# A change to a kernel

A Trainium2 kernel in Tile. Each change is traced through the code before it is run; then its result is given, and at the end why.

## The inputs

From the reference program:

~~~python
D_MODEL = 1024
BATCH = 1
SEQ = 256
DEPTH = 1
PLE_DIM = 256
D_CONF = D_MODEL // 2
D_SC = D_MODEL // 2
N_GROUPS_CONF = 8
N_GROUPS_SC = 8
CONF_KERNEL = 31
SC_KERNEL = 3
FFN_KERNEL = 3
D_FF = 2816
EPS = 1e-6
W_IN_COLS = 2 * D_CONF + 3 * D_SC + 2 * D_MODEL
HEAD_DIM = 64
SWA_Q_HEADS = 8
SWA_KV_HEADS = 2
SWA_GROUP = SWA_Q_HEADS // SWA_KV_HEADS
WINDOW = 128
DIFF_HEADS = 4
DIFF_V_DIM = 2 * HEAD_DIM
SWA_WIDTH = SWA_Q_HEADS * HEAD_DIM
DIFF_WIDTH = DIFF_HEADS * DIFF_V_DIM
MIX_WIDTH = SWA_WIDTH + DIFF_WIDTH
QA_COLS = SWA_Q_HEADS * HEAD_DIM
KA_COLS = SWA_KV_HEADS * HEAD_DIM
VA_COLS = SWA_KV_HEADS * HEAD_DIM
QB_COLS = DIFF_HEADS * 2 * HEAD_DIM
KB_COLS = DIFF_HEADS * 2 * HEAD_DIM
VB_COLS = DIFF_HEADS * DIFF_V_DIM
IN_COLS = QA_COLS + KA_COLS + VA_COLS + QB_COLS + KB_COLS + VB_COLS
Q_BLOCK = 128
D_FF_2 = 4 * D_MODEL
CONV_WIDTH = 3
_drawn_inputs = setup_inputs
def setup_inputs(seed=0):
    out = dict(first_inputs(seed))
    for name, value in second_inputs(seed + 1).items():
        if name != "x":
            out[name + "_2"] = value
    return out
def setup_inputs(seed=0):
    import zlib
    import numpy as np
    out = dict(_drawn_inputs(seed))
    spreads = {}
    factors = {'b_gate': 8.0,
     'ln_a_b': 4.768,
     'conv_f_b': 4.076,
     'g_ple': 5.335,
     'diff_lq1_2': 6.161,
     'diff_lk1_2': 5.218,
     'conv_b_2': 3.421,
     'diff_lq2_2': 64.0,
     'diff_lk2_2': 64.0}
    for name, (base, spread) in spreads.items():
        noise = np.random.default_rng([zlib.crc32(name.encode()), seed]).standard_normal(out[name].shape)
        drawn = base * np.exp(spread * noise) if base else spread * noise
        out[name] = __import__('jax').numpy.asarray(drawn.astype(out[name].dtype))
    for name, factor in factors.items():
        out[name] = (out[name] * factor).astype(out[name].dtype)
    return out
~~~

## The kernel

This version passes the check below. Parts that the changes do not touch are left out, as marked.

~~~python
import heapq
import math
from contextlib import ExitStack
import numpy as np
import concourse.bass as bass
import concourse.tile as tile
from concourse import mybir
from concourse._compat import with_exitstack
from concourse.masks import make_identity
F32 = mybir.dt.float32
F32R = mybir.dt.float32r
AF = mybir.ActivationFunctionType
ALU = mybir.AluOpType
AX = mybir.AxisListType
P = 128
T = 256
DM = 1024
EPS = 1e-6
NEG = -1.0e37
LAMBDA_INIT = 0.8 - 0.6 * math.exp(0.0)
GROUP = 8
def _alibi(n):
    def pow2(m):
        start = 2.0 ** (-8.0 / m)
        return [start ** (i + 1) for i in range(m)]
    if math.log2(n).is_integer():
        s = pow2(n)
    else:
        c = 2 ** int(math.floor(math.log2(n)))
        s = pow2(c) + pow2(2 * c)[0::2][: n - c]
    return [float(v) for v in np.array(sorted(s, reverse=True), dtype=np.float32)]
SLOPES = _alibi(12)
QA_PERM = [h * 64 + d for c in range(4) for h in (c, c + 4) for d in range(64)]
LAG1, LAG2 = 3, 5
def _blocks(name, ms, ks):
    return [(name, k, m) for k in ks for m in ms]
def _order():
# ... lines 38 to 46 left out
    for n, nk in (("w_ple", 2), ("w_b_out", 4), ("w_a_out", 4), ("w_o", 8)):
        for j in range(0, 8, 2):
            o[n, j] = _blocks(n, (j,), range(nk)) + _blocks(n, (j + 1,), range(nk))
            if n == "w_o" and j == 2:
                o[n, 0] = _blocks(n, range(4), r8)
                del o[n, 2]
    def ffn(up, down, n, lag, first, whole):
        o[up, 0] = _blocks(up, [m for j in range(first) for m in (j, n + j)], r8)
        for j in range(first, n):
            o[up, j] = _blocks(up, (j,), r8) + _blocks(up, (n + j,), r8)
            if j >= lag:
                o[down, j - lag] = _blocks(down, r8, (j - lag,))
        for k in range(n - lag, n):
            o[down, k] = _blocks(down, r8, (k,))
# ... lines 61 to 74 left out
ORDER = _order()
# ... lines 76 to 93 left out
GROUPS = _groups()
NBLK = sum(len(g) for g in GROUPS)
VECS = [
# ... lines 97 to 103 left out
VOFF = {}
# ... lines 105 to 108 left out
NV = _o
def _dist():
    q = np.arange(P)[:, None]
    k = np.arange(P)[None, :]
    diag = np.where(q >= k, q - k, -NEG).astype(np.float32)
    prev = (q + P - k).astype(np.float32)
    prev_w = np.where(q + P - k < 128, prev, -NEG).astype(np.float32)
    return np.ascontiguousarray(
        np.stack([np.concatenate([diag, prev_w, diag], 1), np.concatenate([diag, prev, diag], 1)], 1)
    )
ACT_SETS = (AF.Sigmoid, AF.Silu, AF.Gelu_apprx_tanh, AF.Exp)
LOG = []
def MARK(plan, key):
    LOG.append(("mark", str(key), plan.now, plan.clock["dve"], plan.clock["act"]))
class Plan:
    def __init__(self):
        self.clock = dict.fromkeys(("pe", "dve", "act", "pool", "dma"), 0.0)
        self.written, self.read = {}, {}
        self.now, self.heap, self.waiting, self.n, self.busy = 0.0, [], [], 0, False
        self.fill = {"dve": [], "act": []}
        self.table = None
    def at(self, tiles):
        return max([self.written.get(t.tensor.name, 0.0) for t in tiles], default=0.0)
    def op(self, eng, cost, outs, ins):
# ... lines 133 to 149 left out
    def spawn(self, gen):
        try:
            y = next(gen)
        except StopIteration:
            return
        if callable(y):
            self.waiting.append((y, gen))
        elif isinstance(y, str):
            self.fill[y].append(gen)
        else:
            self.n += 1
            at = self.now + y if isinstance(y, (int, float)) else self.at(y) - 0.15
            heapq.heappush(self.heap, (at, self.n, gen))
    def _ready(self):
        moved = True
        while moved:
            moved = False
            for i, (c, g) in enumerate(self.waiting):
                if c():
                    del self.waiting[i]
                    self.spawn(g)
                    moved = True
                    break
    def _idle(self, limit):
        for e, gens in self.fill.items():
            if gens and self.clock[e] < limit:
                return e
        return None
    def work(self, until=0.0):
        if self.busy:
            return
        self.busy = True
        self._ready()
        while True:
            limit = max(self.now, until)
            if self.heap and self.heap[0][0] <= limit:
                at, _, g = heapq.heappop(self.heap)
                self.now = max(self.now, at)
                self.spawn(g)
            else:
                e = self._idle(limit + 0.1)
                if e is None:
                    break
                self.now = max(self.now, min(until, self.clock[e]))
                self.spawn(self.fill[e].pop(0))
            self._ready()
        self.busy = False
    def until(self, cond):
        self.busy = True
        self._ready()
        while not cond():
            e = self._idle(self.heap[0][0] if self.heap else math.inf)
            if e is None:
                at, _, g = heapq.heappop(self.heap)
                self.now = max(self.now, at)
                self.spawn(g)
            else:
                self.now = max(self.now, self.clock[e])
                self.spawn(self.fill[e].pop(0))
            self._ready()
        self.busy = False
class Engine:
    def __init__(self, plan, name, eng):
        self.plan, self.name, self.eng = plan, name, eng
    def __getattr__(self, op):
        f = getattr(self.eng, op)
        def call(*args, **kw):
            r = f(*args, **kw)
            out = kw["out"] if "out" in kw else args[0]
            outs = [out] + [kw[k] for k in ("accum_out",) if k in kw]
            rest = list(args[0 if "out" in kw else 1 :]) + [kw[k] for k in kw if k not in ("out", "accum_out")]
            ins = [a for a in rest if hasattr(a, "tensor")]
            self.plan.op(self.name, self.cost(op, out, ins, args, kw), outs, ins)
            return r
        return call
# ... lines 225 to 254 left out
def block_kernel(ctx: ExitStack, tc: tile.TileContext, w, xT, pT, vec, dist, gpost, out):
    nc = tc.nc
    plan = Plan()
    V, S, G, TE, D = (
# ... lines 259 to 263 left out
    cpool = ctx.enter_context(tc.tile_pool(name="cpool", bufs=1))
    wpool = ctx.enter_context(tc.tile_pool(name="wpool", bufs=3))
    ap = ctx.enter_context(tc.tile_pool(name="ap", bufs=1))
    ps = ctx.enter_context(tc.tile_pool(name="ps", bufs=8, space=bass.MemoryType.PSUM))
    ctx.enter_context(tc.manual_schedule())
    uid = [0]
    def nm(s):
        uid[0] += 1
        return f"{s}{uid[0]}"
    class Bank:
        def __init__(self):
            self.t = ps.tile([P, 512], F32, tag="ps", name=nm("ps"))
            self.open = False
        def __getitem__(self, k):
            return self.t[k]
        def half(self, i):
            return self.t[:, i * T : (i + 1) * T]
        def pair(self):
            return self.t.rearrange("p (a t) -> p a t", a=2)
        def first(self):
            r = not self.open
            self.open = True
            return r
    NC = 79
    def cf():
        return ap.tile([P, T], F32, tag="c", name=nm("cf"), bufs=NC)
    def cr():
        return ap.tile([P, T], F32R, tag="c", name=nm("cr"), bufs=NC)
    def pair():
        return ap.tile([P, 2, T], F32, tag="pair", name=nm("pair"), bufs=10)
    def small(n, tag="small", bufs=12):
        return ap.tile([P, n], F32, tag=tag, name=nm(tag), bufs=bufs)
    raw, split = {}, {}
    offs = [0]
    for g in GROUPS:
        offs.append(offs[-1] + len(g))
    nload, nsplit, pos = [0], [0], [0, 0]
    LEAD, HL = 4, 6
    pool_lo = [0]
    def ring(tag, i, bufs, dtype):
        t = wpool.tile([P, GROUP * P], dtype, tag=tag, name=f"{tag}{i}", bufs=bufs)
        names[tag, i] = t.tensor.name
        old = names.pop((tag, i - bufs), None)
        plan.read[t.tensor.name] = plan.read.get(old, 0.0)
        return t
    names = {}
    POOL_LO, PL1, PL2, LIVE = 8, 0, 0, 4
    def load_to(g):
        while nload[0] <= min(g, len(GROUPS) - 1):
            i = nload[0]
            n = len(GROUPS[i])
            t = ring("raw", i, 4, F32)
            src = w[offs[i] * P * P : offs[i + 1] * P * P].rearrange("(p f) -> p f", p=P)
            D.dma_start(out=t[:, : n * P], in_=src)
            raw[i] = t
            nload[0] += 1
    def split_task(i):
# ... lines 321 to 323 left out
        hi = ring("hi", i, HL, F32R)
        S.copy(hi[:, :n], t[:, :n])
        yield [hi]
        lo = ring("lo", i, HL, F32R)
        e = G if pool_lo[0] and i % 8 < pool_lo[0] else V
        e.tensor_tensor(lo[:, :n], t[:, :n], hi[:, :n].bitcast(F32), op=ALU.subtract)
        split[i] = (hi, lo)
        if i >= 4:
            load_to(i + 4)
    def split_to(g):
        while nsplit[0] <= min(g, len(GROUPS) - 1):
            load_to(nsplit[0])
            plan.spawn(split_task(nsplit[0]))
            nsplit[0] += 1
    def block(b, n=1):
        g, i = pos
        if i == 0:
            split_to(g + LEAD)
            if g not in split:
                plan.until(lambda: g in split)
        assert GROUPS[g][i] == b, (GROUPS[g][i], b)
        hi, lo = split[g]
        r = (hi[:, i * P : (i + n) * P], lo[:, i * P : (i + n) * P])
        i += n
        if i == len(GROUPS[g]):
            split.pop(g)
            g, i = g + 1, 0
        pos[0], pos[1] = g, i
        return r
    def mmul(o, lhsT, rhs, first, last, cost=None):
        TE.matmul(o, lhsT=lhsT, rhs=rhs, start=first, stop=last, skip_group_check=True)
    def run(key, dst, xs, lastk, hook=None):
        MARK(plan, key)
        for n, b in enumerate(ORDER[key]):
            _, k, m = b
            if hook:
                hook(n, k)
            if xs[k] is None:
                plan.until(lambda: xs[k] is not None)
            wh, wl = block(b)
            xh, xl = xs[k]
            plan.work(plan.at((wh, wl, xh, xl)))
            bank, i = dst[m]
            o = bank.half(i)
            mmul(o, wh, xh, bank.first(), False)
            mmul(o, wh, xl, False, False)
            mmul(o, wl, xh, False, k == lastk)
    vt = cpool.tile([P, NV], F32, name="vt")
    gm = cpool.tile([P, 8], F32, name="gm")
    x = [cf() for _ in range(8)]
    D.dma_start(out=gm, in_=vec[:, VOFF["g_mix"] : VOFF["g_mix"] + 8])
    D.dma_start(out=x[0], in_=xT[0])
    load_to(2)
    D.dma_start(out=x[1], in_=xT[1])
    load_to(3)
    ident = cpool.tile([P, P], F32, name="ident")
    make_identity(nc, ident)
    ones = cpool.tile([P, P], F32, name="ones")
    G.memset(ones, 1.0)
    ones512 = cpool.tile([P, P], F32, name="ones512")
    G.memset(ones512, 1.0 / 512)
    means = {}
    for d in (1024, 512, 128):
        m = cpool.tile([P, 1], F32, name=f"mean{d}")
        G.memset(m, 1.0 / d)
        means[d] = m
    mh = cpool.tile([P, 8], F32, name="mh")
    G.memset(mh, -0.5)
    dt = cpool.tile([P, 2, 3 * P], F32, name="dt")
    def preload(func):
        S.activation(small(1, "pre", 1), mh[:, :1], func)
    pt = [None, None]
    def vec1(name, i):
        return vt[:, VOFF[name] + i : VOFF[name] + i + 1]
    def split_task2(src, store, i):
        hi, lo = cr(), cr()
        S.copy(hi, src)
        yield [hi]
        V.tensor_tensor(lo, src, hi.bitcast(F32), op=ALU.subtract)
        store[i] = hi, lo
    def lo_scaled(src, hi, scale, store, i, s=None):
        yield [hi]
        lo = cr()
        V.scalar_tensor_tensor(lo, src, scale, hi.bitcast(F32), op0=ALU.mult, op1=ALU.subtract)
        store[i] = hi, lo
        if s is not None:
            plan.spawn(s.later(src))
    class Sum:
        def __init__(self, n, eng=None):
            self.acc, self.left, self.eng = None, n, eng or G
        def add(self, t):
            if self.acc is None:
                self.acc = t
            else:
                n = cf()
                self.eng.tensor_tensor(n, self.acc, t, op=ALU.add)
                self.acc = n
            self.left -= 1
        def square(self, src, **kw):
            t = cf()
            S.activation(t, src, AF.Square, **kw)
            self.add(t)
        def later(self, src, **kw):
            yield "act"
            self.square(src, **kw)
        def done(self):
            return self.left == 0
        def mean(self, q, d, col=0):
            for h in range(2):
                TE.matmul(
                    q[:, col + h : col + h + 1], lhsT=self.acc[:, h * P : (h + 1) * P], rhs=means[d],
                    start=True, stop=True,
                )
    def rstd(src, n, add=None):
        v = small(n)
        V.tensor_scalar(v, src, EPS, None, op0=ALU.add)
        r = small(n)
        G.tensor_tensor(r, v, mh[:, :n], op=ALU.pow)
        return r
    def spread_mm(q, r2):
        for h in range(2):
            TE.matmul(
                q[:, h * P : (h + 1) * P], lhsT=r2[:, h : h + 1].to_broadcast([P, P]), rhs=ident,
                start=True, stop=True,
            )
    def norm_task(s, d, box, keep=True):
        yield s.done
        yield [s.acc]
        q = Bank()
        s.mean(q, d)
        yield [q.t]
        r = rstd(q[:, :2], 2)
        yield [r]
        spread_mm(q[:, T:], r)
        if keep:
            yield [q.t]
            o = cf()
            S.copy(o, q[:, T:])
            box[0] = o
        else:
            box[0] = q[:, T:]
    def need(box):
        if box[0] is None:
            plan.until(lambda: box[0] is not None)
        return box[0]
    def bc2(r):
        return r.unsqueeze(1).to_broadcast([P, 2, T])
    def evac_pair(q, r):
        u = pair()
        V.tensor_tensor(u, q.pair(), bc2(r), op=ALU.mult)
        return u
    s1, r1 = Sum(8), [None]
    xs = [None] * 8
    def take_x(c):
        hi, lo = cr(), cr()
        S.activation(hi, x[c], AF.Identity, scale=gm[:, c : c + 1])
        V.scalar_tensor_tensor(lo, x[c], gm[:, c : c + 1], hi.bitcast(F32), op0=ALU.mult, op1=ALU.subtract)
        xs[c] = (hi, lo)
        s1.square(x[c])
    plan.spawn(norm_task(s1, DM, r1))
    xn = [None] * 8
    def xn_task():
        yield lambda: r1[0] is not None
        yield [r1[0]]
        ts, hs = [], []
        for c in range(9):
            if c < 8:
                t = cf()
                V.scalar_tensor_tensor(t, x[c], gm[:, c : c + 1], r1[0], op0=ALU.mult, op1=ALU.mult)
                hi = cr()
                S.copy(hi, t)
                ts.append(t)
                hs.append(hi)
# ... lines 497 to 504 left out
    for g, cs in ((0, (2,)), (1, (3,)), (2, (4, 5)), (3, (6, 7))):
# ... lines 506 to 512 left out
    D.dma_start(out=vt, in_=vec)
    qs = [Bank() for _ in range(4)]
    def hook_a(n, k):
        if n % 8 in (2, 6):
            c = 2 * k + 2 + (n % 8 == 6)
            if c < 8:
                take_x(c)
# ... lines 520 to 523 left out
    D.dma_start(out=dt, in_=dist)
    for c in range(2):
        t = cf()
        D.dma_start(out=t, in_=pT[c])
        pt[c] = t
    def pt_task():
        yield 40.0
        for c in range(2):
            plan.spawn(split_task2(pt[c], pt, c))
    plan.spawn(pt_task())
    acc = [None] * 4
    lastconv = [False]
    def conv_task():
        r = need(r1)
        yield [qs[0].t]
        sg = []
        for c in range(4):
            t = cf()
            V.tensor_tensor(t, qs[c].half(1), r, op=ALU.mult)
            S.activation(t, t, AF.Sigmoid)
            sg.append(t)
        av = []
        for c in range(4):
            yield [sg[c]]
            V.tensor_tensor(sg[c], sg[c], r, op=ALU.mult)
            o = qs[c // 2].half(c % 2)
            V.tensor_tensor(o, qs[c].half(0), sg[c], op=ALU.mult)
            av.append(o)
        del sg
        for c in range(4):
            t = cf()
            S.activation(t, av[c], AF.Identity, scale=vec1("conv_a_w", 30 * 4 + c), bias=vec1("conv_a_b", c))
            acc[c] = t
        yield [acc[0]]
        for k in range(29, -1, -1):
            s = 30 - k
            for c in range(4):
                V.scalar_tensor_tensor(
                    acc[c][:, s:], av[c][:, : T - s], vec1("conv_a_w", k * 4 + c), acc[c][:, s:],
                    op0=ALU.mult, op1=ALU.add,
                )
                yield "dve"
        lastconv[0] = True
        pool_lo[0] = 0
    pool_lo[0] = POOL_LO
    plan.spawn(conv_task())
    gates = [None] * 16
    def gate_task(c, q):
        yield [q.t]
        if c < 4:
            u = evac_pair(q, need(r1))
            yield [u]
        for i in range(2):
            g = cf()
            S.activation(g, u[:, i, :] if c < 4 else q.half(i), AF.Sigmoid, bias=vec1("b_gate", c + i))
            gates[c + i] = g
    for c in range(0, 16, 2):
        q = Bank()
        run(("gate", c), {20 + c: (q, 0), 21 + c: (q, 1)}, xs if c < 4 else xn, 7)
        plan.spawn(gate_task(c, q))
    def conv3_first(src, wn, n, j, bn):
        t = cf()
        if bn is None:
            S.activation(t, src, AF.Identity, scale=vec1(wn, 2 * n + j))
        else:
            S.activation(t, src, AF.Identity, scale=vec1(wn, 2 * n + j), bias=vec1(bn, j))
        return t
    def conv3_rest(t, src, wn, n, j):
        for k in (1, 0):
            s = 2 - k
            V.scalar_tensor_tensor(
                t[:, s:], src[:, : T - s], vec1(wn, k * n + j), t[:, s:], op0=ALU.mult, op1=ALU.add
            )
    shl = [None] * 4
    def sc_task(c, q, qb):
        yield [q.t]
        m = cf()
        S.copy(m, q.half(1))
        yield [m]
        V.tensor_tensor(m, q.half(0), m, op=ALU.mult)
# ... lines 604 to 607 left out
        V.tensor_tensor(t, qb.half(0), t, op=ALU.mult)
        yield [t]
        hi, lo = cr(), cr()
        S.copy(hi, t)
        yield [hi]
        V.tensor_tensor(lo, t, hi.bitcast(F32), op=ALU.subtract)
        shl[c] = hi, lo
    ahl = [None] * 4
    def ln_task():
        yield lambda: lastconv[0]
        s = Sum(4, V)
        for c in range(4):
            s.add(acc[c])
        yield [s.acc]
        q = Bank()
        TE.matmul(q[:, :T], lhsT=ones512, rhs=s.acc, start=True, stop=True)
        yield [q.t]
        sv = Sum(4, V)
        ts = []
        for c in range(4):
            V.tensor_tensor(acc[c], acc[c], q[:, :T], op=ALU.subtract)
            t = cf()
            S.activation(t, acc[c], AF.Square)
            ts.append(t)
        for t in ts:
            sv.add(t)
        preload(AF.Silu)
        rl = [None]
        plan.spawn(norm_task(sv, 512, rl, False))
        yield lambda: rl[0] is not None
        yield [rl[0]]
        for c in range(4):
            V.tensor_tensor(acc[c], acc[c], rl[0], op=ALU.mult)
            S.activation(acc[c], acc[c], AF.Silu, scale=vec1("ln_a_g", c), bias=vec1("ln_a_b", c))
        for c in range(4):
            yield [acc[c]]
            plan.spawn(split_task2(acc[c], ahl, c))
    yb = [None] * 8
    def yb_task(j, q):
        yield [q.t]
        for i in range(2):
            t = cf()
            V.tensor_tensor(t, q.half(i), gates[8 + j + i], op=ALU.mult)
            yb[j + i] = t
# ... lines 652 to 657 left out
    def yp_task(j, q):
        yield [q.t]
        for i in range(2):
            t = cf()
            S.copy(t, q.half(i))
            yp[j + i] = t
    for j in range(0, 8, 2):
# ... lines 665 to 672 left out
    def mix_task(j, q):
        yield [q.t]
        for i in range(2):
            t = cf()
            V.tensor_tensor(t, q.half(i), gates[j + i], op=ALU.mult)
            V.tensor_tensor(t, t, yb[j + i], op=ALU.add)
            plan.spawn(split_task2(t, mix, j + i))
    for j in range(0, 8, 2):
        q = Bank()
        run(("w_a_out", j), {j: (q, 0), j + 1: (q, 1)}, ahl, 3)
        plan.spawn(mix_task(j, q))
    s2, r2 = Sum(8), [None]
    h2 = [None] * 8
    def res_task(j, q, s, h, g):
        yield [q.t]
        for i in range(2):
            t = cf()
            V.tensor_tensor(t, q.half(i), x[j + i], op=ALU.add)
            x[j + i] = t
            hi = cr()
            S.activation(hi, t, AF.Identity, scale=vec1(g, j + i))
            plan.spawn(lo_scaled(t, hi, vec1(g, j + i), h, j + i, s))
    plan.spawn(norm_task(s2, DM, r2))
    qs = [Bank(), Bank()]
    run(("w_o", 0), {m: (qs[m // 2], m % 2) for m in range(4)}, mix, 7)
    plan.spawn(res_task(0, qs[0], s2, h2, "g_ffn"))
    plan.spawn(res_task(2, qs[1], s2, h2, "g_ffn"))
    del qs
    for j in (4, 6):
        q = Bank()
        run(("w_o", j), {j: (q, 0), j + 1: (q, 1)}, mix, 7)
        plan.spawn(res_task(j, q, s2, h2, "g_ffn"))
    def ffn_first(up, first, n, h, evac, r):
        qs = [Bank() for _ in range(first)]
        dst = {}
        for j in range(first):
            dst[j], dst[n + j] = (qs[j], 0), (qs[j], 1)
        run((up, 0), dst, h, 7)
        need(r)
        for j in range(first):
            plan.spawn(evac(j, qs[j]))
    f = [None] * 22
    def f1_task(j, q):
        yield [q.t]
        u = evac_pair(q, r2[0])
        yield [u]
        c = conv3_first(u[:, 0, :], "conv_f_w", 22, j, "conv_f_b")
        yield [c]
        conv3_rest(c, u[:, 0, :], "conv_f_w", 22, j)
        yield [c]
        S.activation(c, c, AF.Gelu_apprx_tanh)
        yield [c]
        V.tensor_tensor(c, c, u[:, 1, :], op=ALU.mult)
        yield [c]
        hi, lo = cr(), cr()
        S.copy(hi, c)
        yield [hi]
        V.tensor_tensor(lo, c, hi.bitcast(F32), op=ALU.subtract)
        f[j] = hi, lo
    ffn_first("w_up", 2, 22, h2, f1_task, r2)
    down = [Bank() for _ in range(4)]
    ddst = {m: (down[m // 2], m % 2) for m in range(8)}
    for j in range(2, 22):
        q = Bank()
        run(("w_up", j), {j: (q, 0), 22 + j: (q, 1)}, h2, 7)
        plan.spawn(f1_task(j, q))
        if j >= LAG1:
            run(("w_down", j - LAG1), ddst, f, 21)
    for k in range(22 - LAG1, 22):
        run(("w_down", k), ddst, f, 21)
    pool_lo[0] = PL1
    s3, r3 = Sum(8), [None]
    h3 = [None] * 8
    plan.spawn(norm_task(s3, DM, r3))
    for j in range(0, 8, 2):
        plan.spawn(res_task(j, down[j // 2], s3, h3, "g_ple"))
    del down, ddst
    nsink = small(8, "nsink", 1)
    V.tensor_scalar(nsink, vt[:, VOFF["swa_sinks_2"] : VOFF["swa_sinks_2"] + 8], -1.0, None, op0=ALU.mult)
    gfp = small(8, "gfp", 1)
    V.tensor_tensor(
        gfp, vt[:, VOFF["g_final"] : VOFF["g_final"] + 8],
        vt[:, VOFF["attn_pre_g_2"] : VOFF["attn_pre_g_2"] + 8], op=ALU.mult,
    )
    gsq = ap.tile([P, 8, 2], F32, tag="gsq", name="gsq", bufs=1)
    V.memset(gsq, 1.0 / DM)
    for i in range(2):
        V.tensor_tensor(
            gsq[:, :, 1], gsq[:, :, 1], vt[:, VOFF["g_final"] : VOFF["g_final"] + 8], op=ALU.mult
        )
    q45, n45 = Bank(), [0]
    h4 = [None] * 8
    def ple_task(j, q):
        yield [q.t]
        u = evac_pair(q, r3[0])
        yield [u]
        ts = []
        for i in range(2):
            t = cf()
            S.activation(t, u[:, i, :], AF.Sigmoid)
            ts.append(t)
        if j == 6:
            preload(AF.Exp)
        hs = []
        for i in range(2):
            t = ts[i]
            yield [t]
            V.tensor_tensor(t, t, yp[j + i], op=ALU.mult)
            V.tensor_tensor(t, t, x[j + i], op=ALU.add)
            x[j + i] = t
            hi = cr()
            S.activation(hi, t, AF.Identity, scale=gfp[:, j + i : j + i + 1])
            hs.append(hi)
        for i in range(2):
            yield [hs[i]]
            lo = cr()
            V.scalar_tensor_tensor(
                lo, ts[i], gfp[:, j + i : j + i + 1], hs[i].bitcast(F32), op0=ALU.mult, op1=ALU.subtract
            )
            h4[j + i] = hs[i], lo
        for i in range(2):
            sq = cf()
            S.activation(sq, ts[i], AF.Square)
            yield [sq]
            n45[0] += 1
            for b in range(2):
                mmul(
                    q45[:, 2 * b : 2 * b + 2], sq[:, b * P : (b + 1) * P], gsq[:, j + i, :],
                    q45.first(), n45[0] == 8,
                )
    qs = [Bank(), Bank()]
    run(("w_ple_gate", 0), {m: (qs[m // 2], m % 2) for m in range(4)}, h3, 7)
    need(r3)
    plan.spawn(ple_task(0, qs[0]))
    plan.spawn(ple_task(2, qs[1]))
    del qs
    for j in (4, 6):
        q = Bank()
        run(("w_ple_gate", j), {j: (q, 0), j + 1: (q, 1)}, h3, 7)
        plan.spawn(ple_task(j, q))
    rqp = pair()
    r45 = small(2, "r45", 1)
    rx, rdone, vdone = [None], [False], [False]
    def r45_task():
        yield lambda: n45[0] == 8
        q = q45
        ms = q[:, :4].rearrange("p (b i) -> p i b", i=2)
        yield [q.t]
        r4 = rstd(ms[:, 0, :], 2)
        yield [r4]
        t = small(2)
        V.tensor_tensor(t, ms[:, 1, :], r4, op=ALU.mult)
        V.tensor_tensor(t, t, r4, op=ALU.mult)
        r5 = rstd(t, 2)
        spread_mm(q[:, T:], r4)
        yield [r5]
        V.tensor_tensor(r45, r4, r5, op=ALU.mult)
# ... lines 830 to 847 left out
    def sc_tile(tag, bufs):
        return ap.tile([P, 3 * P], F32, tag=tag, name=nm(tag), bufs=bufs)
    live = [0]
    def softmax_task(qt, kt, p0, d, slope, sink, box):
        yield [qt, kt]
        yield lambda: live[0] < 6
# ... lines 854 to 881 left out
    def qk_evac(q, r, out_):
        yield lambda: rdone[0]
        yield [q.t, rqp]
        u = pair()
        V.tensor_tensor(u, q.pair(), r, op=ALU.mult)
        out_(u)
    def o1(u):
        qa[0], ka[0] = u[:, 0, :], u[:, 1, :]
    def o2(u):
        qa[1], qa[2] = u[:, 0, :], u[:, 1, :]
# ... lines 892 to 898 left out
    def qc_task(q):
        yield lambda: rdone[0]
        yield [q.t, rqp]
        t = cf()
        V.tensor_tensor(t, q.half(0), rqp[:, 0, :], op=ALU.mult)
        qa[3] = t
# ... lines 905 to 911 left out
        box = []
# ... lines 913 to 921 left out
    def swa_task():
# ... lines 923 to 929 left out
        for g in range(2):
            pts = []
            for b in range(3):
# ... lines 933 to 936 left out
                t = ap.tile([P, 512], F32, tag="pT", name=nm("pT"), bufs=4)
                S.copy(t, z.t)
                pts.append(t)
                del z
            for c in range(4):
                pw[g][c] = None
# ... lines 943 to 946 left out
            yield [pts[0]]
            TE.matmul(o0, lhsT=va0, rhs=pts[0], start=True, stop=True)
            yield [pts[1]]
            TE.matmul(o1, lhsT=va0, rhs=pts[1], start=True, stop=False)
            yield [pts[2]]
            TE.matmul(o1, lhsT=va1, rhs=pts[2], start=False, stop=True)
        red = cf()
        for b in range(2):
            yield [yo[b].t]
            sq = ap.tile([P, 512], F32, tag="pT", name=nm("pT"), bufs=4)
            S.activation(sq, yo[b].t, AF.Square)
            yield [sq]
            V.tensor_reduce(
                red[:, b * P : (b + 1) * P], sq.rearrange("p (c t) -> p t c", c=4), axis=AX.X, op=ALU.add
            )
        yield [red]
        q = Bank()
        for b in range(2):
            TE.matmul(q[:, b : b + 1], lhsT=red[:, b * P : (b + 1) * P], rhs=means[512], start=True, stop=True)
        yield [q.t]
        r = rstd(q[:, :2], 2)
        yield [r]
        spread_mm(q[:, T:], r)
        yield [q.t]
        rsw = cf()
        S.copy(rsw, q[:, T:])
        yield [rsw]
        for c in range(4):
            t = cf()
            for b in range(2):
                V.scalar_tensor_tensor(
                    t[:, b * P : (b + 1) * P], yo[b][:, c * P : (c + 1) * P], vec1("swa_out_g_2", c),
                    rsw[:, b * P : (b + 1) * P], op0=ALU.mult, op1=ALU.mult,
                )
            yield [t]
            hi, lo = cr(), cr()
            S.copy(hi, t)
            yield [hi]
            V.tensor_tensor(lo, t, hi.bitcast(F32), op=ALU.subtract)
# ... lines 986 to 989 left out
    for k in range(8):
        if h4[k] is None:
            plan.until(lambda: h4[k] is not None)
        MARK(plan, ("v", k))
        wh, wl = block(ORDER["v", k][0], 5)
        plan.work(plan.at((wh, wl) + h4[k]))
        for tt in range(2):
            plan.work()
            xh, xl = (z[:, tt * P : (tt + 1) * P] for z in h4[k])
            for i, (a, b) in enumerate(((0, 256), (256, 640))):
# ... lines 1000 to 1004 left out
    for tt in range(2):
        vv.append(cpool.tile([P, 640], F32, name=f"vv{tt}"))
    ee = small(2, "ee", 1)
    nlam = small(1, "nlam", 1)
    gsub = small(1, "gsub", 1)
# ... lines 1010 to 1012 left out
        for tt in range(2):
# ... lines 1014 to 1031 left out
    def diff_task(h, q):
        yield [q.t]
        u = pair()
        V.tensor_tensor(u, q.pair(), rqp, op=ALU.mult)
# ... lines 1036 to 1042 left out
        V.tensor_scalar(r1_, r1_, nlam, None, op0=ALU.mult)
        for b, sl in ((0, slice(0, P)), (1, slice(P, 3 * P))):
            V.tensor_scalar(t0[:, sl], t0[:, sl], r0_[:, b : b + 1], None, op0=ALU.mult)
            V.scalar_tensor_tensor(t0[:, sl], t1[:, sl], r1_[:, b : b + 1], t0[:, sl], op0=ALU.mult, op1=ALU.add)
        yield [t0]
        z = Bank()
        for b in range(3):
            TE.transpose(z[:, b * P : (b + 1) * P], t0[:, b * P : (b + 1) * P], ident)
        live[0] -= 2
        yield [z.t]
        pd = sc_tile("pn", 8)
        S.copy(pd, z[:, : 3 * P])
        del z
        yield [pd]
        o = Bank()
        c0 = 128 + h * P
        TE.matmul(o[:, :T], lhsT=vv[0][:, c0 : c0 + P], rhs=pd[:, :T], start=True, stop=False)
        TE.matmul(o[:, P:T], lhsT=vv[1][:, c0 : c0 + P], rhs=pd[:, T:], start=False, stop=True)
        yield [o.t]
        y = cf()
        S.copy(y, o[:, :T])
        yield [y]
        sq = cf()
        V.tensor_tensor(sq, o[:, :T], y, op=ALU.mult)
        V.tensor_scalar(sq, sq, 3.4e38, None, op0=ALU.min)
        del o
        yield [sq]
        q = Bank()
        for b in range(2):
            TE.matmul(q[:, b : b + 1], lhsT=sq[:, b * P : (b + 1) * P], rhs=means[128], start=True, stop=True)
        yield [q.t]
        fin = small(2)
        r = rstd(q[:, :2], 2)
        V.tensor_scalar(fin, q[:, :2], 2.65e36, None, op0=ALU.is_lt)
        yield [r]
        V.tensor_tensor(r, r, fin, op=ALU.mult)
        yield [r]
        spread_mm(q[:, T:], r)
        yield [q.t]
        V.scalar_tensor_tensor(y, y, gsub, q[:, T:], op0=ALU.mult, op1=ALU.mult)
        yield [y]
        hi, lo = cr(), cr()
        S.copy(hi, y)
        yield [hi]
        V.tensor_tensor(lo, y, hi.bitcast(F32), op=ALU.subtract)
        mix[4 + h] = hi, lo
        MARK(plan, ("diff mix", h))
    for h in range(4):
        q = Bank()
        run(("qk", h), {6 + h: (q, 0), 10 + h: (q, 1)}, h4, 7)
        plan.spawn(diff_task(h, q))
        del q
    ob = [Bank() for _ in range(4)]
    odst = {m: (ob[m // 2], m % 2) for m in range(8)}
    for k in range(8):
        run(("w_out_2", k), odst, mix, 7)
    pool_lo[0] = 0
    s7, r7 = Sum(8), [None]
    h7 = [None] * 8
    xt = [[None, None], [None, None]]
    gp = []
    og = []
    acc6 = None
    for p in range(4):
        sq = ap.tile([P, 512], F32, tag="pT", name=nm("pT"), bufs=4)
        S.activation(sq, ob[p].t, AF.Square)
        if p == 3:
            break
        t = cf()
        V.tensor_tensor(t, sq[:, :T], sq[:, T:], op=ALU.add)
        if acc6 is not None:
            V.tensor_tensor(t, t, acc6, op=ALU.add)
        acc6 = t
    q6 = Bank()
    for h in range(2):
        for n, a in enumerate((acc6[:, h * P :], sq[:, h * P :], sq[:, T + h * P :])):
            TE.matmul(q6[:, h : h + 1], lhsT=a[:, :P], rhs=means[DM], start=n == 0, stop=n == 2)
    for p in range(4):
        u = pair()
        for i in range(2):
            S.activation(u[:, i, :], ob[p].half(i), AF.Identity, scale=vec1("attn_post_g_2", 2 * p + i))
        og.append(u)
    spread_mm(q6[:, T:], rstd(q6[:, :2], 2))
    plan.spawn(norm_task(s7, DM, r7))
    def x5_task():
        for j in range(8):
            t = og[j // 2][:, j % 2, :]
            V.tensor_tensor(t, t, q6[:, T:], op=ALU.mult)
            n = cf()
            V.tensor_tensor(n, t, x[j], op=ALU.add)
            x[j] = n
            hi = cr()
            S.activation(hi, n, AF.Identity, scale=vec1("ffn_pre_g_2", j))
            plan.spawn(lo_scaled(n, hi, vec1("ffn_pre_g_2", j), h7, j, s7))
            yield 0.3
    def xt_task():
        for p in range(4):
            yield lambda: h7[2 * p + 1] is not None
            yield [x[2 * p + 1]]
            z = Bank()
            for i in range(2):
                for b in range(2):
                    TE.transpose(z[:, b * T + i * P : b * T + (i + 1) * P], x[2 * p + i][:, b * P : (b + 1) * P], ident)
            yield [z.t]
            for b in range(2):
                if xt[b][p // 2] is None:
                    xt[b][p // 2] = pair()
                S.copy(xt[b][p // 2][:, p % 2, :], z.half(b))
            del z
    plan.spawn(x5_task())
    del ob, odst
    f = [None] * 32
    def f2_task(j, q):
        yield [q.t]
        u = evac_pair(q, r7[0])
        yield [u]
        c = conv3_first(u[:, 0, :], "conv_w_2", 64, j, "conv_b_2")
        d = conv3_first(u[:, 1, :], "conv_w_2", 64, 32 + j, "conv_b_2")
        yield [c]
        conv3_rest(c, u[:, 0, :], "conv_w_2", 64, j)
        S.activation(c, c, AF.Gelu_apprx_tanh)
        yield [d]
        conv3_rest(d, u[:, 1, :], "conv_w_2", 64, 32 + j)
        yield [c]
        V.tensor_tensor(c, c, d, op=ALU.mult)
        yield [c]
        hi, lo = cr(), cr()
        S.copy(hi, c)
        yield [hi]
        V.tensor_tensor(lo, c, hi.bitcast(F32), op=ALU.subtract)
        f[j] = hi, lo
    ffn_first("w_up_2", 4, 32, h7, f2_task, r7)
    plan.spawn(xt_task())
    down = [[Bank() for _ in range(2)] for _ in range(2)]
    def run_down(k):
        if f[k] is None:
            plan.until(lambda: f[k] is not None)
        wh, wl = block(ORDER["w_down_2", k][0], 8)
        fh, fl = f[k]
        f[k] = ()
        plan.work(plan.at((wh, wl, fh, fl)))
        for tt in range(2):
            plan.work()
            a, b = (z[:, tt * P : (tt + 1) * P] for z in (fh, fl))
            for i in range(2):
                o = down[tt][i].t
                cs = slice(i * 512, (i + 1) * 512)
                mmul(o, a, wh[:, cs], k == 0, False)
                mmul(o, a, wl[:, cs], False, False)
                mmul(o, b, wh[:, cs], False, k == 31)
    for i in range(2):
        t = pair().rearrange("p a t -> p (a t)")
        D.dma_start(out=t, in_=gpost[:, i * 512 : (i + 1) * 512])
        gp.append(t)
    for j in range(4, 32):
        q = Bank()
        run(("w_up_2", j), {j: (q, 0), 32 + j: (q, 1)}, h7, 7)
        plan.spawn(f2_task(j, q))
        del q
        if j >= LAG2:
            run_down(j - LAG2)
    for k in range(32 - LAG2, 32):
        run_down(k)
    for tt in range(2):
        sm = small(2)
        for i in range(2):
            t = ap.tile([P, 512], F32, tag="pT", name=nm("pT"), bufs=4)
            S.activation(t, down[tt][i].t, AF.Square, accum_out=sm[:, i : i + 1])
        ogs = []
        for i in range(2):
            t = pair()
            t = t.rearrange("p a t -> p (a t)")
            V.tensor_tensor(t, down[tt][i].t, gp[i], op=ALU.mult)
            ogs.append(t)
        m = small(1)
        V.tensor_tensor(m, sm[:, :1], sm[:, 1:], op=ALU.add)
        V.tensor_scalar(m, m, 1.0 / DM, EPS, op0=ALU.mult, op1=ALU.add)
        r = small(1)
        G.tensor_tensor(r, m, mh[:, :1], op=ALU.pow)
        for i in range(2):
            t = ap.tile([P, 512], F32, tag="pT", name=nm("pT"), bufs=4)
            V.scalar_tensor_tensor(t, ogs[i], r, xt[tt][i].rearrange("p a t -> p (a t)"), op0=ALU.mult, op1=ALU.add)
            D.dma_start(out=out[tt * P : (tt + 1) * P, i * 512 : (i + 1) * 512], in_=t)
def _feat(a):
    a = np.asarray(a, np.float32).reshape(-1, P)
    return a.T
def _host(inputs):
    a = {k: np.asarray(v) for k, v in inputs.items()}
    mats = {k: a[k].reshape(a[k].shape[-2:]) for k in a if k.startswith("w_")}
# ... lines 1232 to 1237 left out
    for g in GROUPS:
        n = len(g)
        v = w[o : o + n * P * P].reshape(P, n, P)
        for i, (name, k, j) in enumerate(g):
            v[:, i, :] = mats[name][k * P : (k + 1) * P, j * P : (j + 1) * P]
        o += n * P * P
# ... lines 1244 to 1253 left out
    pT = np.ascontiguousarray(a["p"].reshape(T, 2, P).transpose(1, 2, 0))
    gpost = np.ascontiguousarray(np.broadcast_to(a["ffn_post_g_2"].reshape(1, DM), (P, DM)))
    return {"w": w, "xT": xT, "pT": pT, "vec": vec, "dist": _dist(), "gpost": gpost}
def kernel(**inputs):
# ... lines 1258 to 1261 left out
    args = [
        nc.dram_tensor(f"{k}_in", list(v.shape), mybir.dt.from_np(v.dtype), kind="ExternalInput").ap()
        for k, v in arrays.items()
    ]
    out = nc.dram_tensor("out_0", [T, DM], F32, kind="ExternalOutput").ap()
# ... lines 1267 to 1272 left out
~~~

## The check

Each version is built for the chip and then run in the instruction-level simulator with its race detector on. The run must end, and the outputs must be finite and agree with the reference within bounds. A version can fail by a data race, a semaphore race, a deadlock, NaN or inf, wrong values, a read of memory that it has not written, or a refusal by the build. The simulator fills memory that was never written with NaN and refuses most reads of bytes that still belong to an earlier tile. Tile gives a tile its slot at its first write; tiles of one tag take their slots in the order in which the code first writes them, while other ready work may be reordered; a deadlock over slots is found when the kernel is built. The race detector takes semaphore waits and drains, with what follows from them, as order. Queue order serves between TensorE's matmuls and transposes, except in the row-tile case below; on another engine it does not order a compute instruction's write after an earlier compute instruction's read, whatever the distance. It also counts as data races, when nothing orders them, two engines on one PSUM bank and 32-partition quadrant, reads included; two matmuls from different row tiles of one tiling mode into one bank and quadrant; and two Pool instructions in which different Q7 cores both read or both write the same 16 partitions, the cores being counted from each operand's start partition. A wait on an engine's compute instruction covers its earlier compute instructions. Most reads of SBUF or PSUM bytes last written under another tensor's name are refused, padding included.

## Change 1, to the kernel above

~~~diff
--- before.py
+++ after.py
@@ -307,6 +307,7 @@
         plan.read[t.tensor.name] = plan.read.get(old, 0.0)
         return t
     names = {}
+    EARLY, LAST2 = 4, 4
     POOL_LO, PL1, PL2, LIVE = 8, 0, 0, 4
     def load_to(g):
         while nload[0] <= min(g, len(GROUPS) - 1):
@@ -428,12 +429,14 @@
             self.square(src, **kw)
         def done(self):
             return self.left == 0
-        def mean(self, q, d, col=0):
-            for h in range(2):
-                TE.matmul(
-                    q[:, col + h : col + h + 1], lhsT=self.acc[:, h * P : (h + 1) * P], rhs=means[d],
-                    start=True, stop=True,
-                )
+    def mean_mm(q, t, d, start=True, stop=True):
+        mmul(q, means[d].to_broadcast([P, P]), t, start, stop)
+    def rstd_row(q):
+        v = cf()
+        V.tensor_scalar(v, q, EPS, None, op0=ALU.add)
+        r = cf()
+        G.tensor_tensor(r, v, mh[:, :1].to_broadcast([P, T]), op=ALU.pow)
+        return r
     def rstd(src, n, add=None):
         v = small(n)
         V.tensor_scalar(v, src, EPS, None, op0=ALU.add)
@@ -446,26 +449,15 @@
                 q[:, h * P : (h + 1) * P], lhsT=r2[:, h : h + 1].to_broadcast([P, P]), rhs=ident,
                 start=True, stop=True,
             )
-    def norm_task(s, d, box, keep=True):
+    def norm_task(s, d, box):
         yield s.done
         yield [s.acc]
         q = Bank()
-        s.mean(q, d)
+        mean_mm(q[:, :T], s.acc, d)
         yield [q.t]
-        r = rstd(q[:, :2], 2)
+        r = rstd_row(q[:, :T])
         yield [r]
-        spread_mm(q[:, T:], r)
-        if keep:
-            yield [q.t]
-            o = cf()
-            S.copy(o, q[:, T:])
-            box[0] = o
-        else:
-            box[0] = q[:, T:]
-    def need(box):
-        if box[0] is None:
-            plan.until(lambda: box[0] is not None)
-        return box[0]
+        box[0] = r
     def bc2(r):
         return r.unsqueeze(1).to_broadcast([P, 2, T])
     def evac_pair(q, r):
@@ -534,7 +526,8 @@
     acc = [None] * 4
     lastconv = [False]
     def conv_task():
-        r = need(r1)
+        yield lambda: r1[0] is not None
+        r = r1[0]
         yield [qs[0].t]
         sg = []
         for c in range(4):
@@ -571,7 +564,8 @@
     def gate_task(c, q):
         yield [q.t]
         if c < 4:
-            u = evac_pair(q, need(r1))
+            yield lambda: r1[0] is not None
+            u = evac_pair(q, r1[0])
             yield [u]
         for i in range(2):
             g = cf()
@@ -633,7 +627,7 @@
             sv.add(t)
         preload(AF.Silu)
         rl = [None]
-        plan.spawn(norm_task(sv, 512, rl, False))
+        plan.spawn(norm_task(sv, 512, rl))
         yield lambda: rl[0] is not None
         yield [rl[0]]
         for c in range(4):
@@ -702,18 +696,18 @@
         q = Bank()
         run(("w_o", j), {j: (q, 0), j + 1: (q, 1)}, mix, 7)
         plan.spawn(res_task(j, q, s2, h2, "g_ffn"))
-    def ffn_first(up, first, n, h, evac, r):
+    def ffn_first(up, first, n, h, evac):
         qs = [Bank() for _ in range(first)]
         dst = {}
         for j in range(first):
             dst[j], dst[n + j] = (qs[j], 0), (qs[j], 1)
         run((up, 0), dst, h, 7)
-        need(r)
         for j in range(first):
             plan.spawn(evac(j, qs[j]))
     f = [None] * 22
     def f1_task(j, q):
-        yield [q.t]
+        yield lambda: r2[0] is not None
+        yield [q.t, r2[0]]
         u = evac_pair(q, r2[0])
         yield [u]
         c = conv3_first(u[:, 0, :], "conv_f_w", 22, j, "conv_f_b")
@@ -729,7 +723,7 @@
         yield [hi]
         V.tensor_tensor(lo, c, hi.bitcast(F32), op=ALU.subtract)
         f[j] = hi, lo
-    ffn_first("w_up", 2, 22, h2, f1_task, r2)
+    ffn_first("w_up", 2, 22, h2, f1_task)
     down = [Bank() for _ in range(4)]
     ddst = {m: (down[m // 2], m % 2) for m in range(8)}
     for j in range(2, 22):
@@ -763,7 +757,8 @@
     q45, n45 = Bank(), [0]
     h4 = [None] * 8
     def ple_task(j, q):
-        yield [q.t]
+        yield lambda: r3[0] is not None
+        yield [q.t, r3[0]]
         u = evac_pair(q, r3[0])
         yield [u]
         ts = []
@@ -802,7 +797,6 @@
                 )
     qs = [Bank(), Bank()]
     run(("w_ple_gate", 0), {m: (qs[m // 2], m % 2) for m in range(4)}, h3, 7)
-    need(r3)
     plan.spawn(ple_task(0, qs[0]))
     plan.spawn(ple_task(2, qs[1]))
     del qs
@@ -961,15 +955,9 @@
             )
         yield [red]
         q = Bank()
-        for b in range(2):
-            TE.matmul(q[:, b : b + 1], lhsT=red[:, b * P : (b + 1) * P], rhs=means[512], start=True, stop=True)
+        mean_mm(q[:, :T], red, 512)
         yield [q.t]
-        r = rstd(q[:, :2], 2)
-        yield [r]
-        spread_mm(q[:, T:], r)
-        yield [q.t]
-        rsw = cf()
-        S.copy(rsw, q[:, T:])
+        rsw = rstd_row(q[:, :T])
         yield [rsw]
         for c in range(4):
             t = cf()
@@ -1068,18 +1056,13 @@
         del o
         yield [sq]
         q = Bank()
-        for b in range(2):
-            TE.matmul(q[:, b : b + 1], lhsT=sq[:, b * P : (b + 1) * P], rhs=means[128], start=True, stop=True)
+        mean_mm(q[:, :T], sq, 128)
         yield [q.t]
-        fin = small(2)
-        r = rstd(q[:, :2], 2)
-        V.tensor_scalar(fin, q[:, :2], 2.65e36, None, op0=ALU.is_lt)
+        r = rstd_row(q[:, :T])
         yield [r]
-        V.tensor_tensor(r, r, fin, op=ALU.mult)
+        V.scalar_tensor_tensor(r, q[:, :T], 2.65e36, r, op0=ALU.is_lt, op1=ALU.mult)
         yield [r]
-        spread_mm(q[:, T:], r)
-        yield [q.t]
-        V.scalar_tensor_tensor(y, y, gsub, q[:, T:], op0=ALU.mult, op1=ALU.mult)
+        V.scalar_tensor_tensor(y, y, gsub, r, op0=ALU.mult, op1=ALU.mult)
         yield [y]
         hi, lo = cr(), cr()
         S.copy(hi, y)
@@ -1102,39 +1085,39 @@
     xt = [[None, None], [None, None]]
     gp = []
     og = []
-    acc6 = None
+    q6 = Bank()
+    t = None
     for p in range(4):
         sq = ap.tile([P, 512], F32, tag="pT", name=nm("pT"), bufs=4)
         S.activation(sq, ob[p].t, AF.Square)
-        if p == 3:
-            break
-        t = cf()
-        V.tensor_tensor(t, sq[:, :T], sq[:, T:], op=ALU.add)
-        if acc6 is not None:
-            V.tensor_tensor(t, t, acc6, op=ALU.add)
-        acc6 = t
-    q6 = Bank()
-    for h in range(2):
-        for n, a in enumerate((acc6[:, h * P :], sq[:, h * P :], sq[:, T + h * P :])):
-            TE.matmul(q6[:, h : h + 1], lhsT=a[:, :P], rhs=means[DM], start=n == 0, stop=n == 2)
+        if p < 3:
+            a, t = t, cf()
+            V.tensor_tensor(t, sq[:, :T], sq[:, T:], op=ALU.add)
+            if p:
+                V.tensor_tensor(t, t, a, op=ALU.add)
+    mean_mm(q6[:, :T], t, DM, True, False)
+    mean_mm(q6[:, :T], sq[:, :T], DM, False, False)
+    mean_mm(q6[:, :T], sq[:, T:], DM, False, True)
     for p in range(4):
         u = pair()
         for i in range(2):
             S.activation(u[:, i, :], ob[p].half(i), AF.Identity, scale=vec1("attn_post_g_2", 2 * p + i))
         og.append(u)
-    spread_mm(q6[:, T:], rstd(q6[:, :2], 2))
+    r6 = rstd_row(q6[:, :T])
     plan.spawn(norm_task(s7, DM, r7))
     def x5_task():
         for j in range(8):
             t = og[j // 2][:, j % 2, :]
-            V.tensor_tensor(t, t, q6[:, T:], op=ALU.mult)
+            V.tensor_tensor(t, t, r6, op=ALU.mult)
             n = cf()
             V.tensor_tensor(n, t, x[j], op=ALU.add)
             x[j] = n
+            if j % 2:
+                og[j // 2] = None
             hi = cr()
             S.activation(hi, n, AF.Identity, scale=vec1("ffn_pre_g_2", j))
             plan.spawn(lo_scaled(n, hi, vec1("ffn_pre_g_2", j), h7, j, s7))
-            yield 0.3
+            yield "dve"
     def xt_task():
         for p in range(4):
             yield lambda: h7[2 * p + 1] is not None
@@ -1153,7 +1136,8 @@
     del ob, odst
     f = [None] * 32
     def f2_task(j, q):
-        yield [q.t]
+        yield lambda: r7[0] is not None
+        yield [q.t, r7[0]]
         u = evac_pair(q, r7[0])
         yield [u]
         c = conv3_first(u[:, 0, :], "conv_w_2", 64, j, "conv_b_2")
@@ -1171,25 +1155,54 @@
         yield [hi]
         V.tensor_tensor(lo, c, hi.bitcast(F32), op=ALU.subtract)
         f[j] = hi, lo
-    ffn_first("w_up_2", 4, 32, h7, f2_task, r7)
+    ffn_first("w_up_2", 4, 32, h7, f2_task)
     plan.spawn(xt_task())
     down = [[Bank() for _ in range(2)] for _ in range(2)]
+    def run_half(tt, k, wh, wl, fh, fl, banks=(0, 1)):
+        plan.work(plan.at((wh, wl, fh, fl)))
+        a, b = (z[:, tt * P : (tt + 1) * P] for z in (fh, fl))
+        for i in banks:
+            o = down[tt][i].t
+            cs = slice(i * 512, (i + 1) * 512)
+            mmul(o, a, wh[:, cs], k == 0, False)
+            mmul(o, a, wl[:, cs], False, False)
+            mmul(o, b, wh[:, cs], False, k == 31)
     def run_down(k):
         if f[k] is None:
             plan.until(lambda: f[k] is not None)
-        wh, wl = block(ORDER["w_down_2", k][0], 8)
-        fh, fl = f[k]
+        ops = block(ORDER["w_down_2", k][0], 8) + f[k]
         f[k] = ()
-        plan.work(plan.at((wh, wl, fh, fl)))
         for tt in range(2):
-            plan.work()
-            a, b = (z[:, tt * P : (tt + 1) * P] for z in (fh, fl))
-            for i in range(2):
-                o = down[tt][i].t
-                cs = slice(i * 512, (i + 1) * 512)
-                mmul(o, a, wh[:, cs], k == 0, False)
-                mmul(o, a, wl[:, cs], False, False)
-                mmul(o, b, wh[:, cs], False, k == 31)
+            run_half(tt, k, *ops)
+    ended = [0, 0, 0]
+    def last_task(tt):
+        sm = small(2)
+        ogs = [pair().rearrange("p a t -> p (a t)") for i in range(2)]
+        for i in range(2):
+            yield lambda: ended[1 + tt] > i
+            t = ap.tile([P, 512], F32, tag="pT", name=nm("pT"), bufs=4)
+            S.activation(t, down[tt][i].t, AF.Square, accum_out=sm[:, i : i + 1])
+            if i == 0:
+                V.tensor_tensor(ogs[i], down[tt][i].t, gp[i], op=ALU.mult)
+        yield [sm]
+        m = small(1)
+        V.tensor_tensor(m, sm[:, :1], sm[:, 1:], op=ALU.add)
+        V.tensor_scalar(m, m, 1.0 / DM, EPS, op0=ALU.mult, op1=ALU.add)
+        V.tensor_tensor(ogs[1], down[tt][1].t, gp[1], op=ALU.mult)
+        r = small(1)
+        G.tensor_tensor(r, m, mh[:, :1], op=ALU.pow)
+        yield [r]
+        for i in range(2):
+            t = ap.tile([P, 512], F32, tag="pT", name=nm("pT"), bufs=4)
+            xi = xt[tt][i].rearrange("p a t -> p (a t)")
+            n = 2 if tt and i else 1
+            for c in range(n):
+                cs = slice(c * 512 // n, (c + 1) * 512 // n)
+                V.scalar_tensor_tensor(t[:, cs], ogs[i][:, cs], r, xi[:, cs], op0=ALU.mult, op1=ALU.add)
+                D.dma_start(
+                    out=out[tt * P : (tt + 1) * P, i * 512 + cs.start : i * 512 + cs.stop], in_=t[:, cs]
+                )
+        ended[0] += 1
     for i in range(2):
         t = pair().rearrange("p a t -> p (a t)")
         D.dma_start(out=t, in_=gpost[:, i * 512 : (i + 1) * 512])
@@ -1201,28 +1214,20 @@
         del q
         if j >= LAG2:
             run_down(j - LAG2)
-    for k in range(32 - LAG2, 32):
+    for k in range(32 - LAG2, 32 - LAST2):
         run_down(k)
+    ws = []
+    for k in range(32 - LAST2, 32):
+        if f[k] is None:
+            plan.until(lambda: f[k] is not None)
+        ws.append(block(ORDER["w_down_2", k][0], 8) + f[k])
     for tt in range(2):
-        sm = small(2)
-        for i in range(2):
-            t = ap.tile([P, 512], F32, tag="pT", name=nm("pT"), bufs=4)
-            S.activation(t, down[tt][i].t, AF.Square, accum_out=sm[:, i : i + 1])
-        ogs = []
-        for i in range(2):
-            t = pair()
-            t = t.rearrange("p a t -> p (a t)")
-            V.tensor_tensor(t, down[tt][i].t, gp[i], op=ALU.mult)
-            ogs.append(t)
-        m = small(1)
-        V.tensor_tensor(m, sm[:, :1], sm[:, 1:], op=ALU.add)
-        V.tensor_scalar(m, m, 1.0 / DM, EPS, op0=ALU.mult, op1=ALU.add)
-        r = small(1)
-        G.tensor_tensor(r, m, mh[:, :1], op=ALU.pow)
-        for i in range(2):
-            t = ap.tile([P, 512], F32, tag="pT", name=nm("pT"), bufs=4)
-            V.scalar_tensor_tensor(t, ogs[i], r, xt[tt][i].rearrange("p a t -> p (a t)"), op0=ALU.mult, op1=ALU.add)
-            D.dma_start(out=out[tt * P : (tt + 1) * P, i * 512 : (i + 1) * 512], in_=t)
+        plan.spawn(last_task(tt))
+        for i in range(2):
+            for n in range(LAST2):
+                run_half(tt, 32 - LAST2 + n, *ws[n], banks=(i,))
+            ended[1 + tt] += 1
+    plan.until(lambda: ended[0] == 2)
 def _feat(a):
     a = np.asarray(a, np.float32).reshape(-1, P)
     return a.T
~~~

### Trace

1. Hunks in diff order.
   - Constants `EARLY, LAST2 = 4, 4`.
   - `Sum.mean` is replaced by `mean_mm` (a `means[d]` column broadcast to [128,128] as lhsT, a [128,256] rhs). `rstd_row` adds two `c` tiles.
   - `norm_task` uses one bank, columns 0:256. `keep` and `need` are removed.
   - `conv_task` and `gate_task` now yield for r1. The `rl` norm result moves to SBUF.
   - `ffn_first`, `f1_task`, `ple_task` and `f2_task` wait in the task, not in the main line.
   - `swa_task` and `diff_task` norms become row form.
   - q6 accumulates three row means. `x5_task` multiplies by `r6` and yields "dve".
   - `run_half`, `last_task` and `ended` are new. The last four k are reordered by token half and bank.

2. `mean_mm` arithmetic. A matmul gives lhsT.T @ rhs, so out[m,t] = sum over k of (1/d)·t[k,t], the same value on all 128 partitions. The old path gave token-major means and `spread_mm` spread them; now every partition already holds the row. Both operands are F32 in SBUF and the output is 256 fp32, 1 KiB of one 2 KiB bank. A stationary operand of step 0 also appears in the kept `spread_mm`, on a [P,1] column. The result is equal apart from rounding.

3. `rstd_row` legality. V reads PSUM and writes `v` in SBUF. Pool reads `v` and `mh[:, :1].to_broadcast([P, T])`, both SBUF, so Pool never touches PSUM. `mh` is memset to -0.5. All operands start at partition 0, so each Q7 core keeps its own 16 partitions. The bytes of `v` and `r` are fully written, 256 columns each.

4. Accumulation flags. `norm_task` passes start=True, stop=True in a bank of its own. For q6 the calls are (True, False), (False, False), (False, True) on the same columns 0:256. By the Trainium skill's PSUM page the first clears the bank's bits and overwrites, and the next two add. Loop by hand: p=0 gives t=s0, p=1 gives t=s1+s0, p=2 gives t=s2+(s1+s0), and p=3 leaves `sq` with the last pair. The two halves of `sq` are then added, so all eight chunks are counted.

5. `diff_task`. `V.scalar_tensor_tensor(r, q[:, :T], 2.65e36, r, is_lt, mult)` takes one tensor input from PSUM and one from SBUF, within the limit of one PSUM input. It gives r or 0 as `fin` did. The squares remain capped at 3.4e38, and each product is about 2.66e36, so the sum stays finite. y·gsub·r reads r after the mask; Tile orders that pair.

6. Does `conv_task` see another `qs`? It reads the closure variable after r1 exists. The rebinding is `qs = [Bank(), Bank()]` at w_o. Before that, gates from c=4 on read `xn`, which needs r1, and `w_a_out` needs `ahl`, which needs `lastconv`. So every `qs` use in `conv_task` is traced by then. Banks meanwhile: four conv, two gate (c=0,2), one norm: 7 of 8.

7. Does a removed `need` let a box be read as None? `f1_task`, `ple_task`, `f2_task` and `gate_task` (c<4) each yield the lambda before indexing the box. `norm_task` depends on squares kept in `fill["act"]`; `until` drains these with limit inf when the heap is empty. No `heappop` on an empty heap follows. Whether an omitted line still calls `need` is not visible.

8. Banks in w_up. Two from `ffn_first`, one norm, j=2 and j=3: five live before `run(("w_down", 0))` demands f[0]. That makes `until` trace the evacuations, then four `down` banks open. In w_up_2: four first, j=4, j=5, norm and one transpose bank z make 8 before `run_down(0)`; q6 is already read by `rstd_row`. z is serial, one at a time. Eight slots suffice.

9. `pair` slots, bufs=10. At w_up_2, gp takes 2, xt 4, leaving 4 for u. If five evacuations were traced back to back, the fifth on VectorE would wait for u0, whose readers come later on VectorE. Can j=4 join tasks 0 to 3? That needs r7 later than the whole j=4 run. Run 0 has 8·8·3=192 matmuls, 24 per k. At N/2.4+2.5 ns each k takes about 2.6 µs, against three short vector operations per j of `x5_task`. So h7[7], the squares and r7 should fall near or before the end of run 0, and the four evacuations then go first. The cost lines are omitted, so this rests on an estimate: a small residual risk. For w_up, f1 tasks 0 to 3 need four pairs, without trouble.

10. `pair` at the end. ogs are first written after f[31] is traced, so all u are past their last reader. xt 4 + gp 2 + ogs 4 = 10 of 10. It fits exactly; `rqp` and `og` have no later reader.

11. Tail blocks. `ws` holds k=28..31: four groups if each k fills one group of 8 (`_groups` is omitted), against HL=6 ring slots. These are the last groups, so `split_to` creates none beyond them. `block(...) + f[k]` is a 4-tuple, matching wh, wl, fh, fl. For tt=0: bank 0 with n=0..3 (k=28..31), then bank 1; the same for tt=1. Every bank receives each k once, with start only at k=0 and stop at k=31.

12. `last_task`. The condition `ended[1 + tt] > i` is true only after the matmuls of that bank are traced, so Square reads the completed sum. PE goes on in other banks. ACT and VectorE reads of one bank are under Tile's bank tracking. `sm` columns 0 and 1 are both written before `yield [sm]` and the add. The split output covers 0:256 and 256:512 of t, each written before its DMA. `until(ended[0] == 2)` forces both tails out. pT has four slots and small twelve; each use is short.

13. `x5_task`: `og[j // 2] = None` occurs after odd j, when both halves have been read. The "dve" generator is drained by `_idle`. `c` tiles: `diff_task` grows by two per task, at most eight. With x 8, h4 16, mix 16 and four tasks of about four tiles, the total is near 56 of 79.

14. Weighing. No value, flag or lifetime fault was found. The riskiest new access is the set of u pairs waiting for r7 beside xt and gp, closed by `plan.until` and the spawn of tasks 0 to 3 after 192 matmuls, which outlast the r7 chain. Next is the read of `down[tt][i].t` before other banks end, closed by `ended[1 + tt] += 1`. The forecast is a pass, with a slot deadlock the main alternative.

Verdict before the run: it passes the check (chance of passing: 85 in 100).

### Result

The version deadlocked.

~~~text
DeadlockException: Deadlock detected!
Tile raw179_7057 (needed by I-7058, InstDMACopy from kernel.py::217) is waiting for a slot of tag 'raw' of pool 'wpool' (bufs=4); all of that tag's slots are held by raw175_6826, raw176_6886, raw177_6914, raw178_6944.
Tile pair732_6978 (needed by I-6979, InstTensorTensor from kernel.py::217) is waiting for a slot of tag 'pair' of pool 'ap' (bufs=10); all of that tag's slots are held by pair716_6812, pair717_6814, pair720_6831, pair721_6833, pair724_6853, pair725_6855, pair728_6970, pair729_6972, pair730_6974, pair731_6976.
If the tiles on a line above must be live at the same time, raise bufs= for their tag or give some of them another tag.
  line 1272, in kernel: with tile.TileContext(nc) as tc:
~~~

## Trying a fix

Step 9 found this fault and dismissed it on an estimate. pair728 to pair731 fit u of tasks 0 to 3, pair732 task 4; the other six fit gp and xt. raw179 is likely blocked behind VectorE. The repair must bound admitted u tiles at four.

~~~diff
--- before.py
+++ after.py
@@ -1136,6 +1136,8 @@
     del ob, odst
     f = [None] * 32
+    ulive = [0]
     def f2_task(j, q):
-        yield lambda: r7[0] is not None
+        yield lambda: r7[0] is not None and ulive[0] < 4
+        ulive[0] += 1
         yield [q.t, r7[0]]
         u = evac_pair(q, r7[0])
@@ -1148,4 +1150,5 @@
         yield [d]
         conv3_rest(d, u[:, 1, :], "conv_w_2", 64, 32 + j)
+        ulive[0] -= 1
         yield [c]
         V.tensor_tensor(c, c, d, op=ALU.mult)
~~~

Task 4 can emit its evacuation only after an earlier task has emitted every reader of its u, so gp 2, xt 4 and u 4 fill exactly ten slots. Waiting tasks are admitted in list order, so f[0] is never blocked. The new risk is that delayed evacuations hold PSUM banks longer: two waiting, four down and one z make seven. A second fault in the reordered tail could also have been hidden. A pass is likely. Chance of passing: 80 in 100.

The patched version passed the check.

The run confirms that capping admitted tasks at four cures the build's deadlock. It was not run on a chip. It does not separately prove that `raw179` was blocked behind VectorE. The waits in the tasks stay. The count rises before `yield [q.t, r7[0]]`, so a task counts against the four while still waiting for its bank's matmuls, before it has written its u. The forecast's seven banks are the count at `run_down(0)`, not a bound for later j.

## Why change 1 failed

The rule that decides the case is the build's slot rule together with VectorE's fixed order: a tile's first write cannot wait for a slot that only later instructions of the same engine can free. The four free `pair` slots follow from `bufs=10` and the long-lived `gp` and `xt` tiles.

Before the change, `need(r)` in `ffn_first` forced r7 before the first four tasks were spawned and before the j=4 run was written. The first four tasks could not pile up with the fifth while waiting for r7.

On a chip. The build stops while the instructions are being ordered, so no program exists and nothing reaches a chip.

The trace in hindsight. Step 9 found the right place and the right sum, then closed it on a time estimate. It used the isolated bf16 matmul gap for `F32R` operands and weighed it mainly against the vector operations of `x5_task`. That task yields "dve", each square yields "act", and the mean and `rstd_row` still follow.

Step 9 also set matmul time on the engine against the r7 chain. A waiting task resumes by the plan's clock, and `run` advances that through `plan.work(plan.at((wh, wl, xh, xl)))`, the estimated time of the operands, among others.

No line forced r7 before the j=4 task was spawned, and `f2_task` had no cap before `evac_pair`. That alone showed that five calls could be written together.

Step 14 called this closed "by `plan.until`", but the printed calls in `run` and `block` wait for h7 or weights, not for r7. The one in `run_down` is first reached at j=5, after the j=4 and j=5 tasks are spawned. Step 7 checked the removed `need` only for a box read as None, not for the backlog that it had bounded. Step 10's count of ten at the tail holds.

To carry over. When a forced wait before spawning tasks becomes a wait inside each task, count how many can resume at once and add the long-lived tiles of their tag. More tiles than slots are a deadlock only where the awaited slot's last readers must come after the waiting write. Close the case with the order of those readers or with a line that bounds the count, never with an estimate of timing.
